# Two attention layers with gating, residuals and norms over 1024 tokens

A Trainium2 kernel in Tile, and a series of changes to it. Each change is traced through the code, then its result is given.

The kernel runs two layers over 1024 tokens, and most matrix products use high and low halves through `mm3`. Layer B's attention walks `w`, four steps to a head and eight to a pair: `full` scores two 128-row tiles, `expo` takes exponentials, `turned` transposes them, `high` and `low` split the transposes, and `values` and `output` follow two steps later. Work for later pairs (`b_qk`, `b_turn`, `b_weights`) is issued between these steps. Tiles share pools: `G` with 33 slots, `H` with 14, single slots in `BS`, and PSUM tags "t" with four and "s" with two. Inside `layer_b_attention`, `ORDERED` keeps PE, SP, Activation and DVE in written order, while semaphores and slot releases order the engines against each other.

## The inputs

The reference program's inputs, by name, type and shape:

~~~text
x: float32 [1, 1024, 1024]
c: float32 [1, 1024]
rel_bias: float32 [32, 18]
ada_w: float32 [2, 1024, 3072]
ada_b: float32 [2, 3072]
ln_g: float32 [2, 1024]
ln_b: float32 [2, 1024]
a_w_in: float32 [1, 1024, 4608]
a_w_out: float32 [1, 1152, 1024]
b_w_in: float32 [1, 1024, 1440]
b_q_norm: float32 [1, 256]
b_w_uq: float32 [1, 256, 1536]
b_kv_norm: float32 [1, 128]
b_w_ukv: float32 [1, 128, 2048]
b_w_out: float32 [1, 1024, 1024]
~~~

## The kernel

This version passes the check below. Parts that the changes do not touch are left out, as marked.

~~~python
import itertools
import math
import numpy as np
import concourse.bass as bass
import concourse.tile as tile
from concourse import mybir
F32 = mybir.dt.float32
F32R = mybir.dt.float32r
AF = mybir.ActivationFunctionType
ALU = mybir.AluOpType
AX = mybir.AxisListType
PSUM = bass.MemoryType.PSUM
DRAM = bass.MemoryType.DRAM
P = 128
S = 1024
D = 1024
NK = D // P
NPAIR_A = 9
NPAIR_B = 8
ALPHA = math.sqrt(2.0)
NEG = -1e30
MAX_F = 3.0e38
SHARE = (7, 5, 7, 7, 7, 7, 7, 7)
ZEROS = (10, 2, 4, 4)
AHEAD = 1.08
HALVES = (slice(0, 512), slice(512, 1024))
LAST = (slice(0, 512), slice(512, 768), slice(768, 1024))
FIXED = {mybir.EngineType.PE, mybir.EngineType.SP}
ORDERED = FIXED | {mybir.EngineType.Activation, mybir.EngineType.DVE}
def f32(ap):
    return ap.bitcast(F32)
def weave(*gens):
    live = [[g, 0.0, float(total)] for g, total in gens]
    while live:
        it = min(live, key=lambda e: e[1] / e[2])
        try:
            it[1] += next(it[0])
        except StopIteration:
            live.remove(it)
def steps(gen, n):
    for _ in itertools.islice(gen, n):
        yield 1.0
def chain(*gens):
    for g in gens:
        yield from g
class Trunk:
    def __init__(self, nc, tc, A, out):
        self.nc, self.tc, self.A, self.out = nc, tc, A, out
        self.n = 0
        self.bias = {}
    def nm(self, s):
        self.n += 1
        return f"{s}_{self.n}"
    def gt(self, dt=F32, name="g", shape=(P, 1024)):
        return self.G.tile(list(shape), dt, tag="g", name=self.nm(name))
    def ht(self, dt=F32, name="h", shape=(P, 1024)):
        return self.H.tile(list(shape), dt, tag="h", name=self.nm(name))
    def bank(self, name="b"):
        return self.PS.tile([P, 512], F32, tag="b", name=self.nm(name))
    def mm3(self, out, wh, wl, xh, xl, start, stop):
        mm = self.nc.tensor.matmul
        mm(out, wh, xh, start=start, stop=False)
        mm(out, wh, xl, start=False, stop=False)
        mm(out, wl, xh, start=False, stop=stop)
    def w_load(self, src, width=1024):
        t = self.gt(F32, "wraw")
        self.nc.sync.dma_start(t[:, :width], src)
        return t
    def w_split(self, raw, width=1024, lo_engine=None):
        h, l = self.gt(F32R, "wh"), self.gt(F32R, "wl")
        self.nc.scalar.activation(h[:, :width], raw[:, :width], AF.Copy)
        (lo_engine or self.nc.gpsimd).tensor_tensor(l[:, :width], raw[:, :width], f32(h[:, :width]), op=ALU.subtract)
        return h, l
    def run(self):
        nc, tc, A = self.nc, self.tc, self.A
        with tc.tile_pool(name="C", bufs=1) as self.C, tc.tile_pool(name="G", bufs=33) as self.G, tc.tile_pool(
            name="DR", bufs=1, space=DRAM
        ) as self.DR:
            self.PS_cm = tc.tile_pool(name="PS", bufs=8, space=PSUM)
            self.PS = self.PS_cm.__enter__()
            self.PB_cm = tc.tile_pool(name="PB", bufs=1, space=PSUM)
            with tc.tile_pool(name="KP", bufs=1) as self.KP:
# ... lines 83 to 87 left out
            with tc.manual_schedule(engines=FIXED):
                with tc.tile_pool(name="M", bufs=1) as self.M, tc.tile_pool(name="H", bufs=14) as self.H, tc.tile_pool(
                    name="BS", bufs=1
                ) as self.BS:
                    self.layer_a_gate()
                    self.b_in = self.layer_b_in()
                    self.layer_a_out()
                    for _ in self.b_in:
                        pass
                    with tc.manual_schedule(engines=ORDERED):
                        self.layer_b_attention()
                    self.layer_b_out()
                    self.PB_cm.__exit__(None, None, None)
    def consts(self):
        nc, A = self.nc, self.A
        C = self.C
        self.ident = C.tile([P, P], F32, name="ident")
        self.ones = C.tile([P, 1], F32, name="ones")
        nc.gpsimd.memset(self.ones, 1.0)
        self.ones_r = C.tile([P, P], F32R, name="ones_r")
        self.eps = C.tile([P, 2], F32, name="eps")
        nc.gpsimd.memset(self.eps[:, 0:1], 1e-5)
        nc.gpsimd.memset(self.eps[:, 1:2], 1e-6)
        self.sc = C.tile([P, NK], F32, name="sc")
        self.bcol = C.tile([P, NK, 2], F32, name="bcol")
        self.mcol = C.tile([P, NK, 2], F32, name="mcol")
        self.bcol1 = C.tile([P, 4, NK], F32, name="bcol1")
        self.mcol1 = C.tile([P, 2, NK], F32, name="mcol1")
        self.stat = [C.tile([P, 2, 6, 8], F32, name=f"stat{g}") for g in range(3)]
    def startup(self):
        nc, A, KP = self.nc, self.A, self.KP
        sync = nc.sync
        zt = self.gt(F32R, "zeros")
        nc.vector.memset(f32(zt)[:, 0:640], 0.0)
        pz = self.bank("pz")
        def zeros(n):
            for _ in range(n):
                nc.tensor.matmul(pz, zt[:, 0:P], zt[:, P : P + 512], start=True, stop=True)
# ... lines 126 to 128 left out
        def load_ada(dd):
            t = [self.gt(F32, "ada") for _ in range(2)]
            for j in range(2):
                sync.dma_start(t[j], A["ada_ss0"][dd, :, j * 1024 : (j + 1) * 1024])
            return t
        def load_x(dd, parts=(slice(0, 1024),)):
            t = self.gt(F32, "xc")
            for sl in parts:
                sync.dma_start(t[:, sl], A["xt"][dd][:, sl])
            return t
        def load_d(dd):
            adas[dd], xcs[dd] = load_ada(dd), load_x(dd)
# ... lines 141 to 153 left out
        self.a_queue, self.a_ready, self.a_cur, self.a_next = {}, {}, 2, 3
        self.uh, self.ul = [None] * NK, [None] * NK
        acc_psum = [None] * 3
        accs, pms = {}, {}
        def mod_acc(dd):
            w = [adas[dd][k // 4][:, (k % 4) * 256 : (k % 4) * 256 + 256] for k in range(8)]
            n = SHARE[dd]
            a = KP.tile([P, 256], F32, tag="ot", bufs=3, name=self.nm("acc"))
# ... lines 162 to 175 left out
        def mod_col(dd):
            pm = pms.pop(dd)
            for j in range(2):
                nc.scalar.activation(
                    self.mcol[:, dd, j : j + 1], pm[:, j : j + 1], AF.Identity, bias=self.bcol[:, dd, j : j + 1]
                )
# ... lines 182 to 190 left out
        def u_lo(dd, sl=slice(0, 1024)):
            nc.vector.tensor_tensor(self.ul[dd][:, sl], xcs[dd][:, sl], f32(self.uh[dd][:, sl]), op=ALU.subtract)
        def all_of(gen):
            for _ in gen:
                pass
        def in_block(dd, blocks=(0, 1, 2)):
# ... lines 197 to 210 left out
            for b, n, w, u, hf in todo:
# ... lines 212 to 217 left out
                yield 1.0
        def split(b):
            whl.append(self.w_split(raws[b], lo_engine=nc.vector))
        zeros(ZEROS[0])
# ... lines 222 to 268 left out
    def bias_load(self):
        nc, A = self.nc, self.A
        rb = self.KP.tile([33, P], F32, name="rb")
        oh = self.KP.tile([33, 3 * 512], F32, tag="vt", bufs=1, name="oh")
# ... lines 273 to 277 left out
        self.lines = self.KP.tile([96, 512], F32, name="lines")
        self.lines_d = [self.DR.tile([6, 512], F32, name=f"lines_d{g}") for g in range(3)]
    def bias_line(self, g, copy=True):
        rb, oh = self.bias_in
        pl = self.pl[g] = self.bank("pl")
        self.nc.tensor.matmul(pl, rb, oh[:, g * 512 : g * 512 + 512], start=True, stop=True)
        if copy:
            self.bias_copy(g)
    def bias_copy(self, g):
        rows = slice(32 * g, 32 * g + 6)
        self.nc.scalar.copy(self.lines[rows, :], self.pl.pop(g)[rows, :])
    def bias_write(self, g):
        self.nc.gpsimd.dma_start(self.lines_d[g], self.lines[32 * g : 32 * g + 6, :])
    def bias_tile(self, head):
# ... lines 292 to 295 left out
        bt = self.KP.tile([P, 3, 256], F32, tag="bias", bufs=2, name=self.nm("bias"))
# ... lines 297 to 307 left out
    def a_prefetch(self, b):
        if self.a_next <= b and self.a_next < self.A["wa"].shape[0]:
            self.a_queue[self.a_next] = self.w_load(self.A["wa"][self.a_next])
            self.a_next += 1
    def a_dest(self, p):
        g = p // 3
        d = {}
        if g < 2:
            d["qh"], d["ql"] = [self.gt(F32R, "qh") for _ in range(2)], self.gt(F32R, "ql")
            d["k"] = [self.KP.tile([P, 1152], F32R, tag=f"k{e}", bufs=2, name=self.nm("k")) for e in range(2)]
            d["vT"] = self.KP.tile([P, 1152], F32, tag="vT", bufs=1, name=self.nm("vT"))
# ... lines 319 to 322 left out
        else:
            d["q"] = self.gt(F32, "q2")
            d["k"] = self.KP.tile([P, 1152], F32, tag="k0", bufs=2, name=self.nm("k2"))
            d["vT"] = self.KP.tile([P, 1152], F32, tag="vT", bufs=1, name=self.nm("vT2"))
        return d
    def a_view(self, t, g, hf, pad):
        if g == 0:
            return t[:, pad + hf * 512 : pad + hf * 512 + 512]
        if g == 1:
            return t[:, 0:1024].rearrange("p (r j) -> p r j", r=4)[:, :, hf * 128 : hf * 128 + 128]
        return t[:, 0:1024].rearrange("p (i j) -> p i j", i=8)[:, :, hf * 64 : hf * 64 + 64]
    def a_evac(self, kind, p, d, hf, ps):
        nc = self.nc
        g = p // 3
# ... lines 337 to 362 left out
    def a_vtok(self, p, d):
# ... lines 364 to 367 left out
        d["vt"] = self.KP.tile(shape, dt, tag="vt", bufs=1, name=self.nm("vt"))
# ... lines 369 to 383 left out
    def a_proj(self, p):
        d = self.a_dst[p] = self.a_dest(p)
        for kind in "qkv":
            for hf, ps, cost in self.a_block():
                if ps is not None:
                    self.a_evac(kind, p, d, hf, ps)
                yield cost
# ... lines 391 to 410 left out
    def a_units(self, p):
        g = p // 3
        return 4 if g < 2 else 2
    def zero_padded(self, dt):
        z = [
            [self.KP.tile([P, 256], dt, tag=f"zq{e}{i}", bufs=1, name=self.nm("zq" + "fr"[dt == F32R])) for i in range(2)]
# ... lines 417 to 422 left out
    def a_attn(self, p):
# ... lines 424 to 431 left out
        stage = self.zq
        def staged(i):
            e, up = i // 4, i % 4
            own = slice(64 * e, 64 * e + 64)
            src = (d["ql"] if g < 2 else d["q"])[own, up * 256 : up * 256 + 256]
            nc.gpsimd.tensor_copy(stage[e][i % 2][own, :], f32(src) if g < 2 else src)
        def front(i):
# ... lines 439 to 444 left out
            sb = self.KP.tile([P, 512], F32, tag="sb", bufs=3, name=self.nm("sb"))
# ... lines 446 to 473 left out
        def middle(i):
# ... lines 475 to 479 left out
            if g == 2:
                h = self.KP.tile([P, 256], F32, tag="ot", bufs=3, name=self.nm("pt2"))
# ... lines 482 to 495 left out
        def back(i):
# ... lines 497 to 526 left out
            if up % 2 == 1:
# ... lines 528 to 540 left out
                else:
                    tmp = self.KP.tile([P, 512], F32, tag="ot", bufs=3, name=self.nm("ot"))
# ... lines 543 to 565 left out
    def layer_a_attention(self):
        nc = self.nc
        self.o = {}
        self.rows_d = self.DR.tile([2, 1, 1024], F32, name="rows_d")
        nc.vector.tensor_copy(self.ones_r, self.ones.to_broadcast([P, P]))
        self.pt0 = []
        for i in range(2):
            self.pt0.append([self.KP.tile([P, 1024], F32R, name=f"pt0{x}{i}") for x in "hl"])
# ... lines 574 to 589 left out
    def a_early_gates(self, n):
        for b in range(n):
            t = self.early[b] = self.gt(F32, "graw")
            for hf, ps, cost in self.a_block():
                if ps is not None:
                    self.nc.scalar.copy(t[:, hf * 512 : hf * 512 + 512], ps)
                yield cost
    def merge_lines(self):
        nc = self.nc
        X, Y = self.ht(F32, "X"), self.ht(F32, "Y")
        part = lambda t, i, n=1: t[0:48, i * P : (i + n) * P]
        stat_d = self.DR.tile([2, 2, 48, P], F32, name="stat_d")
        self.f_d = self.DR.tile([3, 6, 1024], F32, name="f_d")
# ... lines 603 to 624 left out
        V = nc.vector
        def got(s, g):
            t = part(X, 3 * s + g)
            return t if g == 0 else t.rearrange("p (r j) -> p j r", j=32 if g == 1 else 16)
        def put(i, g):
            t = part(Y, i)
            return t if g == 0 else t.rearrange("p (j r) -> p j r", j=32 if g == 1 else 16)
# ... lines 632 to 645 left out
    def factors(self, b):
        t = self.fs[b] = self.ht(F32, "f")
        for e in range(2):
            h = 2 * (b % 3) + e
            self.nc.sync.dma_start(t[64 * e : 64 * e + 64, :], self.f_d[b // 3, h : h + 1, :].to_broadcast([64, 1024]))
    def y_block(self, b):
        nc = self.nc
        if b + 2 < NPAIR_A:
            self.factors(b + 2)
        o = self.o[b]
        nc.vector.tensor_tensor(o, o, self.fs.pop(b), op=ALU.mult)
        nc.gpsimd.tensor_tensor(o, o, self.gs.pop(b), op=ALU.mult)
# ... lines 658 to 660 left out
        def load(s):
            if s < len(jobs):
                r, hf, k = jobs[s]
                nc.sync.dma_start(slots[s % 3], A["ada_row"][r, k, :, hf * 512 : hf * 512 + 512])
# ... lines 665 to 697 left out
    def ada_first(self):
        t = [self.KP.tile([P, 1152], F32, tag="k1", bufs=2, name=self.nm("ada")) for _ in range(2)]
        slots = [t[0][:, 512:1024], t[1][:, 0:512], t[1][:, 512:1024]]
        h, l = self.pt0[0][0][:, 0:512], self.pt0[0][1][:, 0:512]
        row = lambda: self.KP.tile([P, 512], F32, tag="ot", bufs=3, name=self.nm("row"))
        return self.ada_rows(range(3), t[0][:, 0:512], slots, h, l, self.bank, row)
    def ada_last(self):
        t = [self.gt(F32, "ada") for _ in range(3)]
        hl = self.gt(F32R, "adhl")
        slots = [t[1][:, 0:512], t[1][:, 512:1024], t[2][:, 0:512]]
        return self.ada_rows(
            (3,), t[0][:, 0:512], slots, hl[:, 0:512], hl[:, 512:1024], self.mbank, lambda: t[0][:, 512:1024]
        )
    def ada_row(self, r):
        t = self.ht(F32, "row")
        self.nc.sync.dma_start(t, self.rows_d[r].to_broadcast([P, 1024]))
        return t
    def ln_row(self, i):
        t = self.ht(F32, "lnrow")
        self.nc.sync.dma_start(t, self.A["ln"][i : i + 1, :].to_broadcast([P, 1024]))
        return t
# ... lines 719 to 736 left out
    def layer_a_out(self):
# ... lines 738 to 740 left out
        self.xn_d = self.DR.tile([8, P, 1024], F32, name="xn_d")
        raws, hl, yts, xr = {}, {}, {}, {}
        self.modulation_cols()
        def fetch(w):
            if w < 2 * n:
                raws[w] = self.w_load(A["wo_a"][w % n])
# ... lines 747 to 753 left out
        def residual(t):
            xr[t] = self.gt(F32, "xr")
            nc.sync.dma_start(xr[t], A["x"][t * P : t * P + P, :])
# ... lines 757 to 764 left out
        def gated(i, t):
            z = self.gt(F32, "z")
            for hf in range(2):
                ns = slice(hf * 512, hf * 512 + 512)
                nc.vector.tensor_tensor(z[:, ns], ps[i][hf], gate[:, ns], op=ALU.mult)
            self.waiting.append(self.a_norm(t, z, xr.pop(t)))
        fetch(0)
        fetch(1)
# ... lines 773 to 812 left out
    def a_banks(self):
        return [[self.bank("po") for _ in range(2)] for _ in range(4)]
    def modulation_cols(self):
        V = self.nc.vector
# ... lines 817 to 822 left out
    def pump(self, n=1):
        for _ in range(n):
            self.pumped += 1
            if self.waiting and self.pumped % 2 == 1:
                self.active.append(self.waiting.pop(0))
            for g in list(self.active):
                if next(g, None) is None:
                    self.active.remove(g)
    def norm_stages(self, z, other, a, eps):
        nc = self.nc
        mv = self.M.tile([P, 6], F32, tag="mv", bufs=5, name=self.nm("mv"))
# ... lines 834 to 844 left out
    def a_norm(self, i, z, xr):
        nc = self.nc
        yield from self.norm_stages(z, xr, ALPHA, self.eps[:, 0:1])
        nc.gpsimd.dma_start(self.xn_d[i], z)
        self.u1[i] = z
# ... lines 850 to 859 left out
    def layer_b_in(self):
        nc, A = self.nc, self.A
        wl = self.wl
        nb = self.M.tile([P, 512], F32, tag="rden", bufs=2, name="normb")[:, 0:384]
        nc.sync.dma_start(nb, A["bnorm"].to_broadcast([P, 384]))
        nc.vector.tensor_scalar(nb[:, 0:256], nb[:, 0:256], 96.0**-0.5, None, op0=ALU.mult)
        ktab = self.M.tile([P, 512], F32, tag="rden", bufs=2, name="ktab")
        ktab = ktab[:, 0:256].rearrange("p (i a c) -> p i a c", i=8, a=2)
        nc.sync.dma_start(ktab, A["ktab"])
        U = [[(self.gt(F32R, "u1h"), self.gt(F32R, "u1l")) for _ in range(2)] for _ in range(4)]
        self.lat = [(self.gt(F32R, "lath"), self.gt(F32R, "latl")) for _ in range(3)]
        self.kb = [[self.ht(F32R, "kb") for _ in range(2)] for _ in range(2)]
        self.kr = self.M.tile([P, 512], F32R, name="kr")
# ... lines 873 to 892 left out
        def latents(i):
# ... lines 894 to 900 left out
            ss = self.M.tile([P, 4], F32, tag="ss", bufs=2, name=self.nm("ss"))
            tmp = self.M.tile([P, 64], F32, tag="krt", bufs=1, name=self.nm("krt"))
# ... lines 903 to 921 left out
        def latents_t(i):
            t, c = ln[i % 2], i * P
            pt = self.bank("plt")
            for j in range(4):
                nc.tensor.transpose(pt[:, j * P : j * P + P], t[:, j * P : j * P + P], self.ident)
            dst = [(h[:, c : c + P], l[:, c : c + P], slice(0, P), j) for j, (h, l) in enumerate(self.lat)]
            for h, l, rows, j in dst:
                src = pt[rows, j * P : j * P + P]
                nc.scalar.copy(h, src)
                nc.vector.tensor_tensor(l, src, f32(h), op=ALU.subtract)
            sl = slice((i % 4) * P, (i % 4) * P + P)
            for rows in ((slice(0, P),) if i < 4 else (slice(32, 64), slice(96, 128))):
                nc.scalar.copy(self.kr[rows, sl], pt[rows, 3 * P : 4 * P])
            nc.vector.tensor_tensor(
                self.kb[0][1][64:96, c : c + P], pt[32:64, 3 * P : 4 * P], f32(self.kr[32:64, sl]), op=ALU.subtract
            )
        transposes(0, (0, 1))
# ... lines 939 to 954 left out
        latents_t(6)
        self.wu, self.wv, self.q, self.gT, self.rope_d = {}, {}, {}, [], {}
        def gate(b, hf, bank):
            if hf == 0:
                self.gT.append(self.gt(F32, "gT"))
            h, l = ready[b]
            ps = bank("pg")
            for kb in range(NK):
                ks = slice(kb * P, kb * P + P)
                uh, ul = (t[:, (kb % 2) * 512 : (kb % 2) * 512 + 512] for t in U[kb // 2][hf])
                self.mm3(ps, h[:, ks], l[:, ks], uh, ul, kb == 0, kb == NK - 1)
                if 2 <= b <= 4 and kb % 2:
                    next(gate1, None)
                yield 648.0
            nc.scalar.activation(self.gT[b][:, hf * 512 : hf * 512 + 512], ps, AF.Silu)
        gate1 = None
        for b in range(8):
            if b + 2 < 8:
                gq[b + 2] = self.bw_load(b + 2)
            first = gate(b, 0, self.bank if b < 2 else self.mbank)
            if b < 7:
                for _ in first:
                    pass
            else:
                weave((first, 5184.0), (self.b_turn_first(), 2600.0))
            if b == 0:
                latents_t(7)
            if b + 1 < 8:
                ready[b + 1] = self.bw_split(gq.pop(b + 1))
            if b < 6:
                for _ in gate(b, 1, self.bank if b < 2 else self.mbank):
                    pass
            if b == 1:
                self.PS_cm.__exit__(None, None, None)
                self.PB = self.PB_cm.__enter__()
            if b == 0:
                self.kb.append([self.ht(F32R, "kb") for _ in range(2)])
                self.b_rope_rows()
            if b == 1:
                gate1 = self.ada_last()
            if b == 2:
                self.wuraw = {}
                self.b_wload(0)
                self.b_weights(0)
                self.b_tab()
        for _ in gate1:
            pass
        weave((chain(gate(6, 1, self.mbank), gate(7, 1, self.mbank)), 10368.0), (self.b_qk_first(), 4500.0))
    def bw_load(self, b):
        t = self.ht(F32, "wgraw")
        self.nc.sync.dma_start(t, self.A["wg_b"][b])
        return t
    def bw_split(self, raw):
        h, l = self.ht(F32R, "wgh"), self.ht(F32R, "wgl")
        self.nc.scalar.activation(h, raw, AF.Copy)
        self.nc.gpsimd.tensor_tensor(l, raw, f32(h), op=ALU.subtract)
        return h, l
    def b_wload(self, p):
        if p >= NPAIR_B:
            return
        A, BS = self.A, self.BS
        raw = BS.tile([P, 640], F32, tag="wuraw", bufs=1, name=self.nm("wuraw"))
        n = 384 if p % 2 else 640
        self.nc.sync.dma_start(raw[:, 0:n], A["wu_o" if p % 2 else "wu_e"][p // 2])
        rv = None
        if p % 2 == 0:
            rv = BS.tile([P, 256], F32, tag="wvraw", bufs=1, name=self.nm("wvraw"))
            self.nc.sync.dma_start(rv, A["wv"][p // 2])
        self.wuraw[p] = raw, rv, n
    def b_weights(self, p):
        nc, BS = self.nc, self.BS
        raw, rv, n = self.wuraw.pop(p)
        h = BS.tile([P, 640], F32R, tag="wuh", bufs=1, name=self.nm("wuh"))
        l = BS.tile([P, 640], F32R, tag="wul", bufs=1, name=self.nm("wul"))
        nc.scalar.activation(h[:, 0:n], raw[:, 0:n], AF.Copy)
        nc.gpsimd.tensor_tensor(l[:, 0:n], raw[:, 0:n], f32(h[:, 0:n]), op=ALU.subtract)
        self.wu[p] = (h, l)
        if rv is not None:
            h = BS.tile([P, 256], F32R, tag="wvh", bufs=1, name=self.nm("wvh"))
            l = BS.tile([P, 256], F32R, tag="wvl", bufs=1, name=self.nm("wvl"))
            nc.scalar.activation(h, rv, AF.Copy)
            nc.gpsimd.tensor_tensor(l, rv, f32(h), op=ALU.subtract)
            self.wv[p // 2] = (h, l)
        self.b_wload(p + 1)
    def b_v(self, quad, j):
        nc = self.nc
        h, l = self.wv[quad]
        if j == 0:
            self.vq[quad] = []
        elif j == 3:
            self.wv.pop(quad)
        ch, cl = self.lat[2]
        ps = self.mbank()
        for n in range(2):
            ts = slice((2 * j + n) * P, (2 * j + n) * P + P)
            self.mm3(ps[:, n * 256 : n * 256 + 256], ch[:, ts], cl[:, ts], h, l, True, True)
        def split():
            t = self.gt(F32R, "vq")
            self.vq[quad].append(t)
            t = t.rearrange("p (a q c) -> p a q c", a=4, c=64)
            src = ps.rearrange("p (a e c) -> p a e c", a=4, e=2)
            hi, lo = t[:, :, 0:4:3, :], t[:, :, 1:3, :]
            nc.scalar.copy(hi, src)
            nc.vector.tensor_tensor(lo, src, f32(hi), op=ALU.subtract)
        return split
    def b_rope_rows(self):
        dma, first = self.nc.gpsimd.dma_start, self.kb[0][1]
        for j in range(2):
            dma(first[96:128, j * 512 : j * 512 + 512], self.kr[32 * j : 32 * j + 32, :])
        for n in (1, 2):
            dma(self.kb[n][1][64:128, :], first[64:128, :])
    def b_product(self, w, c, sl):
        h, l = w
        ps = self.mbank()
        for kb in range(2):
            ws = slice(c + kb * P, c + kb * P + P)
            self.mm3(ps, h[:, ws], l[:, ws], self.lat[kb][0][:, sl], self.lat[kb][1][:, sl], kb == 0, kb == 1)
        return ps
    def b_tab(self):
        self.cs = self.ht(F32, "cs")
        self.nc.sync.dma_start(self.cs, self.A["qtab"])
    def b_rope_store(self, rd, ab, sl, engine):
        nc = self.nc
        hl = self.ht(F32R, "rope")
        nc.scalar.activation(hl[:, 0:512], ab[:, 0:512], AF.Copy)
        engine.tensor_tensor(hl[:, 512:1024], ab[:, 0:512], f32(hl[:, 0:512]), op=ALU.subtract)
        for a in range(2):
            for x in range(2):
                nc.sync.dma_start(rd[:, x, a, :, sl], f32(hl[64 * a : 64 * a + 64, x * 512 : x * 512 + 512]))
    def b_rope_rows_d(self, p):
        rd = self.rope_d[p] = self.rope_d[p + 1] = self.DR.tile([4, 2, 2, 16, 1024], F32, name=f"rope_d{p}")
        return rd
    def b_turn_first(self):
        V = self.nc.vector
        rd = self.b_rope_rows_d(0)
        for hf in range(2):
            sl = slice(hf * 512, hf * 512 + 512)
            ps = self.b_product(self.wu[0], 384, sl)
            yield 1300.0
            ab = self.ht(F32, "ab")
            cos, sin = self.cs[0:64, sl], self.cs[64:128, sl]
            for a in range(2):
                x, y = slice(64 * a, 64 * a + 64), slice(64 - 64 * a, 128 - 64 * a)
                V.tensor_tensor(ab[x, 0:512], ps[x, :], cos, op=ALU.mult)
                V.tensor_tensor(ab[y, 512:1024], ps[x, :], sin, op=ALU.mult)
            yield 0.0
            for rows, op in ((slice(0, 64), ALU.subtract), (slice(64, 128), ALU.add)):
                V.tensor_tensor(ab[rows, 0:512], ab[rows, 0:512], ab[rows, 512:1024], op=op)
            yield 0.0
            self.b_rope_store(rd, ab, sl, V)
    def b_tabs(self):
        self.tabs = [self.gt(F32, "tab") for _ in range(2)]
        for i, t in enumerate(self.tabs):
            for a in range(2):
                self.nc.sync.dma_start(t[64 * a : 64 * a + 64, :], self.A["qtab"][64 * i : 64 * i + 64, :])
    def b_turn(self, p, hf):
        nc = self.nc
        if hf == 0:
            self.b_rope_rows_d(p)
        sl = slice(hf * 512, hf * 512 + 512)
        ps = self.b_product(self.wu[p], 384, sl)
        ab = []
        def turn():
            t = self.ht(F32, "ab")
            for i in range(2):
                nc.vector.tensor_tensor(t[:, i * 512 : i * 512 + 512], ps, self.tabs[i][:, sl], op=ALU.mult)
            if hf:
                self.tabs = None
            w = self.ht(F32, "absw")
            for a in range(2):
                nc.sync.dma_start(w[64 * a : 64 * a + 64, 0:512], t[64 - 64 * a : 128 - 64 * a, 512:1024])
            for rows, op in ((slice(0, 64), ALU.subtract), (slice(64, 128), ALU.add)):
                nc.gpsimd.tensor_tensor(t[rows, 0:512], t[rows, 0:512], w[rows, 0:512], op=op)
            ab.append(t)
        def store():
            self.b_rope_store(self.rope_d[p], ab.pop(), sl, nc.gpsimd)
        return turn, store
    def b_heads(self, p):
        self.heads = [(self.gt(F32R, "q"), self.gt(F32R, "q"), self.kb[(2 * p + e) % 3]) for e in range(2)]
    def b_rotary(self, p):
        nc = self.nc
        third = (self.ht if p else self.gt)(F32R, "q3")
        rd = self.rope_d.pop(p)
        for e, (qa, qb, k) in enumerate(self.heads):
            rows = rd[2 * (p % 2) + e]
            nc.sync.dma_start(f32(qb[64:128, :]), rows.rearrange("x a c t -> (x a c) t"))
            q3 = third[:, e * 512 : e * 512 + 512]
            for g in range(4):
                src = rows[0].rearrange("a c (i z t) -> (a c) i z t", z=2, t=P)[:, :, g // 2, :]
                nc.sync.dma_start(f32(q3[32 * g : 32 * g + 32, :]).rearrange("p (i t) -> p i t", t=P), src)
            self.q[2 * p + e] = (qa, qb, q3)
    def b_qk(self, p, kind, hf):
        nc = self.nc
        w = h, l = self.wu[p]
        sl = slice(hf * 512, hf * 512 + 512)
        heads = self.heads
        up, down = slice(0, 64), slice(64, 128)
        if kind == "q":
            ps = self.b_product(w, 0, sl)
            places = [(((qa, up), (qb, up)), ((qa, down),)) for qa, qb, k in heads]
        else:
            ps = self.mbank()
            ch, cl = self.lat[2]
            self.mm3(ps, h[:, 256:384], l[:, 256:384], ch[:, sl], cl[:, sl], True, True)
            places = [(((k[0], up), (k[0], down)), ((k[1], up),)) for qa, qb, k in heads]
        def staged():
            hl = self.ht(F32R, "hl")
            nc.scalar.copy(hl[:, 0:512], ps)
            nc.vector.tensor_tensor(hl[:, 512:1024], ps, f32(hl[:, 0:512]), op=ALU.subtract)
            for x in range(2):
                for e in range(2):
                    src = f32(hl[64 * e : 64 * e + 64, x * 512 : x * 512 + 512])
                    for t, rows in places[e][x]:
                        nc.sync.dma_start(f32(t[rows, sl]), src)
        def direct():
            for e in range(2):
                src = ps[64 * e : 64 * e + 64, :]
                for t, rows in places[e][0]:
                    nc.scalar.copy(t[rows, sl], src)
            for e in range(2):
                (t, rows), = places[e][1]
                h, hr = places[e][0][0]
                nc.vector.tensor_tensor(t[rows, sl], ps[64 * e : 64 * e + 64, :], f32(h[hr, sl]), op=ALU.subtract)
        return staged if p else direct
    def b_qk_first(self):
        self.b_heads(0)
        self.b_rotary(0)
        for hf in range(2):
            for kind, cost in (("q", 1300.0), ("k", 650.0)):
                split = self.b_qk(0, kind, hf)
                yield cost
                split()
                yield 0.0
    def mbank(self, name="m"):
        return self.PB.tile([P, 512], F32, tag="t", bufs=4, name=self.nm(name))
    def layer_b_attention(self):
        nc = self.nc
        st, dens, rden = {}, {}, {}
        den_d = self.DR.tile([32, 512], F32, name="den_d")
        def full(w, a):
            hd, t = w // 4, 2 * (w % 4)
            (qa, qb, q3), k = self.q[hd], self.kb[hd % 3]
            ts = slice((t + a) * P, (t + a) * P + P)
            for n, (q, kk) in enumerate(((qa, k[0]), (qb, k[1]))):
                for j in range(2):
                    ks = slice(j * 512, j * 512 + 512)
                    nc.tensor.matmul(sc[w][a][:, ks], q[:, ts], kk[:, ks], start=n == a == 0, stop=n == a == 1)
            if a and w % 4 == 3:
                self.q.pop(hd)
        def small(w):
# ... lines 1205 to 1213 left out
        def maximum(w, a):
            m = mx[w, a] = self.M.tile([P, 4], F32, tag="mb", bufs=4, name=self.nm("mb"))
            nc.vector.tensor_reduce(m[:, 0:1], sc[w][a], axis=AX.X, op=ALU.max, negate=True)
        def expo(w, a):
            hd, t = w // 4, 2 * (w % 4) + a
            if t == 0:
                dens[hd] = self.M.tile([P, 8], F32, tag="den", bufs=3, name=self.nm("den"))
            pr = prs[w, a] = self.ht(F32, "pr")
            nc.scalar.activation(
                pr, sc[w][a], AF.Exp, bias=mx.pop((w, a))[:, 0:1], accum_out=dens[hd][:, t : t + 1]
# ... lines 1224 to 1226 left out
        def reciprocal(w):
            d = dens[w // 4][:, 2 * (w % 4) - 2 : 2 * (w % 4) + 2]
            nc.vector.reciprocal(d, d)
        def turned(w, a):
            pr = prs.pop((w, a))
            tb[w, a] = []
            for j in range(2):
                t = self.mbank("t")
                for c in range(4):
                    kt = 4 * j + c
                    nc.tensor.transpose(t[:, c * P : c * P + P], pr[:, kt * P : kt * P + P], self.ident)
                tb[w, a].append(t)
        def part(w, a, j, x):
            return pts[w][j][x].rearrange("p (k q) -> p k q", k=4)[:, :, a * P : a * P + P]
        def high(w, a):
            if a == 0:
                pts[w] = [(self.gt(F32R, "pth"), self.gt(F32R, "ptl")) for _ in range(2)]
            for j in range(2):
                nc.scalar.copy(part(w, a, j, 0), tb[w, a][j].rearrange("p (k q) -> p k q", k=4))
        def low(w, a):
            for j, t in enumerate(tb.pop((w, a))):
                src = t.rearrange("p (k q) -> p k q", k=4)
                nc.vector.tensor_tensor(part(w, a, j, 1), src, f32(part(w, a, j, 0)), op=ALU.subtract)
# ... lines 1250 to 1262 left out
        def spread(v, bank):
            hd = v // 2
            t = rden[v] = self.M.tile([P, 512], F32, tag="rden", bufs=2, name=self.nm("rden"))
# ... lines 1266 to 1270 left out
        def output(w):
# ... lines 1272 to 1274 left out
            g = self.gT[hd // 2][mine, t0 : t0 + 256]
            w3 = self.ht(F32, "osum")
            nc.scalar.copy(w3[mine, 0:256], po[other, 0:256])
            if w % 2:
# ... lines 1279 to 1281 left out
        def normalise(v):
            hd = v // 2
            mine = slice(64 * (hd % 2), 64 * (hd % 2) + 64)
            g = self.gT[hd // 2][mine, v % 2 * 512 : v % 2 * 512 + 512]
            nc.gpsimd.tensor_tensor(g, g, rden.pop(v)[mine, :], op=ALU.mult)
# ... lines 1287 to 1290 left out
        for w in range(nw + 2):
            p, r = divmod(w, 8)
            now, old = w < nw, 1 <= w <= nw
            more = p + 1 < NPAIR_B
            if now:
                sc[w] = [self.PB.tile([P, 1024], F32, tag="s", bufs=2, name=self.nm("s")) for _ in range(2)]
# ... lines 1297 to 1309 left out
                full(w, 1)
                maximum(w, 1)
            if old:
                turned(w - 1, 1)
                high(w - 1, 1)
                low(w - 1, 1)
            splits = []
            if p % 2 == 0 and now and r < 2:
                splits += [self.b_v(p // 2, j) for j in (range(4) if w == 0 else () if w == 1 else (2 * r, 2 * r + 1))]
            if more and r == 3:
                self.b_heads(p + 1)
            if more and 3 <= r <= 6:
                splits.append(self.b_qk(p + 1, "kqkq"[r - 3], (r - 3) // 2))
            if more and p % 2 and r in (0, 2):
                turn, store = self.b_turn(p + 1, r // 2)
                splits.append(turn)
                rot.append((w + 1, store))
            late = splits.pop() if w >= 8 and r == 1 and p % 2 == 0 and splits else None
            for f in splits[:2]:
                f()
            if now:
                expo(w, 1)
            for f in splits[2:]:
                f()
            if more and r == 6:
                self.b_rotary(p + 1)
            if w >= 2:
                values(w - 2)
                output(w - 2)
            if late:
                late()
            while rot and rot[0][0] <= w:
                rot.pop(0)[1]()
            if w == 0:
                self.b_weights(1)
            if r == 7 and p + 2 < NPAIR_B:
                self.b_weights(p + 2)
                if p % 2 == 0:
                    self.b_tabs()
            if p == 7:
                if r < 4:
                    self.b_wo_load(r)
                if 1 <= r <= 4:
                    self.b_wo_split(r - 1, nc.gpsimd)
                if r >= 5:
                    self.b_yt(r - 5, 0)
                if r == 7:
                    for b in range(4, 8):
                        self.b_wo_load(b)
            if w == nw:
                self.b_yt(3, 0)
                self.b_rows()
                self.b_out_blocks(0, range(4))
            if w == nw + 1:
                self.b_out_blocks(1, range(4))
            if w >= 5 and w % 2:
                normalise((w - 5) // 2)
        self.b_last = lambda: normalise(31)
    def b_wo_load(self, b):
        raw = self.woraw[b] = self.ht(F32, "woraw")
        self.nc.sync.dma_start(raw, self.A["wo_b"][b])
    def b_wo_split(self, b, lo_engine):
        self.wo[b] = self.w_split(self.woraw.pop(b), lo_engine=lo_engine)
    def b_yt(self, b, hf):
        nc = self.nc
        src = self.gT[b][:, hf * 512 : hf * 512 + 512]
        y = self.yt[b, hf] = self.gt(F32R, "ytb")
        nc.scalar.activation(y[:, 0:512], src, AF.Copy)
        nc.vector.tensor_tensor(y[:, 512:1024], src, f32(y[:, 0:512]), op=ALU.subtract)
    def b_out_blocks(self, i, blocks, pieces=HALVES):
        if i not in self.po:
            if i < 7:
                self.po[i] = self.PB.tile([P, 1024], F32, tag="s", bufs=2, name=self.nm("po"))
            else:
                self.po[i] = [self.mbank("po") for _ in LAST]
        ts = slice((i % 4) * P, (i % 4) * P + P)
        tl = slice(512 + ts.start, 512 + ts.stop)
        for b in blocks:
            h, l = self.wo[b]
            y = self.yt[b, i // 4]
            for ns in pieces:
                ps = self.po[i][:, ns] if i < 7 else self.po[i][LAST.index(ns)][:, 0 : ns.stop - ns.start]
                self.mm3(ps, y[:, ts], y[:, tl], h[:, ns], l[:, ns], b == 0, b == 7)
    def b_rows(self):
        self.row_gate = self.ada_row(1)
        self.row_g = self.ln_row(0)
        self.xs = {0: self.b_x(0)}
    def b_x(self, i):
        t = self.ht(F32, "x1")
        self.nc.sync.dma_start(t, self.xn_d[i])
        return t
    def layer_b_out(self):
        nc = self.nc
        for b in range(4, 8):
            self.b_wo_split(b, nc.gpsimd if b == 6 else nc.vector)
            self.b_yt(b, 0)
        gate, rg, xs = self.row_gate, self.row_g, self.xs
        rb = self.ln_row(1)
        for t in (rg, rb):
            nc.scalar.mul(t, t, ALPHA)
        def x1(i):
            if i not in xs:
                xs[i] = self.b_x(i)
            t = xs[i]
            nc.gpsimd.tensor_tensor(t, t, rg, op=ALU.mult)
            nc.gpsimd.tensor_tensor(t, t, rb, op=ALU.add)
        def finish(i):
            z, x = self.ht(F32, "zb"), xs.pop(i)
            mv = self.M.tile([P, 6], F32, tag="mv", bufs=5, name=self.nm("mv"))
            nc.vector.tensor_tensor(z, self.po.pop(i), gate, op=ALU.mult)
            nc.vector.scalar_tensor_tensor(z, x, 1.0, z, op0=ALU.mult, op1=ALU.add, accum_out=mv[:, 0:1])
            nc.vector.tensor_scalar(mv[:, 1:2], mv[:, 0:1], -1.0 / D, None, op0=ALU.mult)
            yield 1
            nc.scalar.activation(x, z, AF.Square, bias=mv[:, 1:2], accum_out=mv[:, 2:3])
# ... lines 1424 to 1428 left out
        def last(i):
            z, w = self.ht(F32, "zb"), self.ht(F32, "xnb")
            mv = self.M.tile([P, 12], F32, name="mvl")
            c, mean = mv[:, 3:4], mv[:, 4:5]
            x = xs.pop(i)
            def square(n, ns):
                nc.scalar.activation(x[:, ns], z[:, ns], AF.Square, bias=c, accum_out=mv[:, n : n + 1])
            for n, ns in enumerate(LAST):
                self.b_out_blocks(i, range(8), (ns,))
                ps = self.po[i][n][:, 0 : ns.stop - ns.start]
                nc.vector.tensor_tensor(z[:, ns], ps, gate[:, ns], op=ALU.mult)
                nc.vector.scalar_tensor_tensor(
                    z[:, ns], x[:, ns], 1.0, z[:, ns], op0=ALU.mult, op1=ALU.add, accum_out=mv[:, n : n + 1]
                )
                if n == 1:
                    nc.vector.tensor_tensor(mv[:, 0:1], mv[:, 0:1], mv[:, 1:2], op=ALU.add)
                    nc.vector.tensor_scalar(c, mv[:, 0:1], -1.0 / ns.stop, None, op0=ALU.mult)
                    square(5, slice(0, ns.stop))
                    yield 1
            square(6, LAST[-1])
            nc.vector.tensor_scalar(mean, mv[:, 0:1], mv[:, 2:3], -1.0 / D, op0=ALU.add, op1=ALU.mult)
            nc.vector.tensor_tensor(mv[:, 7:8], mean, c, op=ALU.subtract)
            nc.vector.scalar_tensor_tensor(mv[:, 7:8], mv[:, 7:8], -float(D), mv[:, 7:8], op0=ALU.mult, op1=ALU.mult)
            nc.vector.tensor_tensor(mv[:, 7:8], mv[:, 7:8], mv[:, 5:6], op=ALU.add)
            nc.vector.scalar_tensor_tensor(
# ... lines 1454 to 1460 left out
            nc.vector.reciprocal(mv[:, 9:10], mv[:, 8:9])
            for n, ns in enumerate(HALVES):
                nc.vector.scalar_tensor_tensor(w[:, ns], w[:, ns], mv[:, 9:10], lnb[:, ns], op0=ALU.mult, op1=ALU.add)
                (nc.sync, nc.scalar)[n].dma_start(self.out[i * P : i * P + P, ns], w[:, ns])
# ... lines 1465 to 1469 left out
        for i in range(7):
            self.b_out_blocks(i, range(4 if i < 2 else 0, 8))
            if i in (1, 2):
                for b in range(4 * i - 4, 4 * i):
                    self.b_yt(b, 1)
            if i < 6:
                x1(i + 2)
# ... lines 1477 to 1488 left out
def _bucket_onehot():
    oh = np.zeros((33, 3, 512), np.float32)
    for g, (dil, sub) in enumerate(((1, 1), (4, 1), (16, 2))):
        off = np.arange(-255, 257)
        m = off // sub
# ... lines 1494 to 1503 left out
def _arrays(inputs):
    c = np.ascontiguousarray
    I = {k: np.asarray(v) for k, v in inputs.items()}
# ... lines 1507 to 1547 left out
def kernel(**inputs):
# ... lines 1549 to 1552 left out
    A = {k: nc.dram_tensor(k, v.shape, mybir.dt.from_np(v.dtype), kind="ExternalInput").ap() for k, v in arrays.items()}
    out = nc.dram_tensor("out", (S, D), F32, kind="ExternalOutput").ap()
# ... lines 1555 to 1559 left out
~~~

## The check

Each version is built for the chip and then run in the instruction-level simulator with its race detector on. The run must end, and the outputs must be finite and agree with the reference within bounds. A version can fail by a data race (a PSUM bank conflict among them), a semaphore race, a deadlock, NaN or inf, wrong values, a read of memory that it has not written, or a refusal by the build. The simulator fills memory that was never written with NaN and refuses most reads of bytes that still belong to an earlier tile. Tile gives a tile its slot at its first write; tiles of one tag take their slots in the order in which the code first writes them, while other ready work may be reordered; a deadlock over slots is found when the kernel is built.

## Change 1, to the kernel above

~~~diff
--- before.py
+++ after.py
@@ -96,7 +96,7 @@
                         pass
                     with tc.manual_schedule(engines=ORDERED):
                         self.layer_b_attention()
-                    self.layer_b_out()
+                        self.layer_b_out()
                     self.PB_cm.__exit__(None, None, None)
     def consts(self):
         nc, A = self.nc, self.A
@@ -972,7 +972,7 @@
             if b + 2 < 8:
                 gq[b + 2] = self.bw_load(b + 2)
             first = gate(b, 0, self.bank if b < 2 else self.mbank)
-            if b < 7:
+            if b != 6:
                 for _ in first:
                     pass
             else:
@@ -993,13 +993,14 @@
             if b == 1:
                 gate1 = self.ada_last()
             if b == 2:
-                self.wuraw = {}
+                self.wuraw, self.wvraw = {}, {}
                 self.b_wload(0)
                 self.b_weights(0)
+                self.b_vweights(0)
                 self.b_tab()
         for _ in gate1:
             pass
-        weave((chain(gate(6, 1, self.mbank), gate(7, 1, self.mbank)), 10368.0), (self.b_qk_first(), 4500.0))
+        weave((chain(gate(6, 1, self.mbank), gate(7, 1, self.mbank)), 10368.0), (self.b_qk_first(), 4000.0))
     def bw_load(self, b):
         t = self.ht(F32, "wgraw")
         self.nc.sync.dma_start(t, self.A["wg_b"][b])
@@ -1030,12 +1031,16 @@
         nc.gpsimd.tensor_tensor(l[:, 0:n], raw[:, 0:n], f32(h[:, 0:n]), op=ALU.subtract)
         self.wu[p] = (h, l)
         if rv is not None:
-            h = BS.tile([P, 256], F32R, tag="wvh", bufs=1, name=self.nm("wvh"))
-            l = BS.tile([P, 256], F32R, tag="wvl", bufs=1, name=self.nm("wvl"))
-            nc.scalar.activation(h, rv, AF.Copy)
-            nc.gpsimd.tensor_tensor(l, rv, f32(h), op=ALU.subtract)
-            self.wv[p // 2] = (h, l)
+            self.wvraw[p // 2] = rv
         self.b_wload(p + 1)
+    def b_vweights(self, quad):
+        nc, BS = self.nc, self.BS
+        rv = self.wvraw.pop(quad)
+        h = BS.tile([P, 256], F32R, tag="wvh", bufs=1, name=self.nm("wvh"))
+        l = BS.tile([P, 256], F32R, tag="wvl", bufs=1, name=self.nm("wvl"))
+        nc.scalar.activation(h, rv, AF.Copy)
+        nc.gpsimd.tensor_tensor(l, rv, f32(h), op=ALU.subtract)
+        self.wv[quad] = (h, l)
     def b_v(self, quad, j):
         nc = self.nc
         h, l = self.wv[quad]
@@ -1102,11 +1107,14 @@
                 V.tensor_tensor(ab[rows, 0:512], ab[rows, 0:512], ab[rows, 512:1024], op=op)
             yield 0.0
             self.b_rope_store(rd, ab, sl, V)
-    def b_tabs(self):
-        self.tabs = [self.gt(F32, "tab") for _ in range(2)]
-        for i, t in enumerate(self.tabs):
+    def b_tabs(self, hf):
+        t = self.tabs[hf] = self.gt(F32, "tab")
+        for i in range(2):
             for a in range(2):
-                self.nc.sync.dma_start(t[64 * a : 64 * a + 64, :], self.A["qtab"][64 * i : 64 * i + 64, :])
+                self.nc.sync.dma_start(
+                    t[64 * a : 64 * a + 64, i * 512 : i * 512 + 512],
+                    self.A["qtab"][64 * i : 64 * i + 64, hf * 512 : hf * 512 + 512],
+                )
     def b_turn(self, p, hf):
         nc = self.nc
         if hf == 0:
@@ -1115,12 +1123,11 @@
         ps = self.b_product(self.wu[p], 384, sl)
         ab = []
         def turn():
-            t = self.ht(F32, "ab")
+            t, tab = self.ht(F32, "ab"), self.tabs.pop(hf)
             for i in range(2):
-                nc.vector.tensor_tensor(t[:, i * 512 : i * 512 + 512], ps, self.tabs[i][:, sl], op=ALU.mult)
-            if hf:
-                self.tabs = None
-            w = self.ht(F32, "absw")
+                part = slice(i * 512, i * 512 + 512)
+                nc.vector.tensor_tensor(t[:, part], ps, tab[:, part], op=ALU.mult)
+            w = self.gt(F32, "absw")
             for a in range(2):
                 nc.sync.dma_start(w[64 * a : 64 * a + 64, 0:512], t[64 - 64 * a : 128 - 64 * a, 512:1024])
             for rows, op in ((slice(0, 64), ALU.subtract), (slice(64, 128), ALU.add)):
@@ -1179,12 +1186,11 @@
     def b_qk_first(self):
         self.b_heads(0)
         self.b_rotary(0)
-        for hf in range(2):
-            for kind, cost in (("q", 1300.0), ("k", 650.0)):
-                split = self.b_qk(0, kind, hf)
-                yield cost
-                split()
-                yield 0.0
+        for kind, hf, cost in (("k", 0, 650.0), ("k", 1, 650.0), ("q", 0, 1300.0)):
+            split = self.b_qk(0, kind, hf)
+            yield cost
+            split()
+            yield 0.0
     def mbank(self, name="m"):
         return self.PB.tile([P, 512], F32, tag="t", bufs=4, name=self.nm(name))
     def layer_b_attention(self):
@@ -1313,15 +1319,22 @@
                 turned(w - 1, 1)
                 high(w - 1, 1)
                 low(w - 1, 1)
+            if r == 7 and p % 2 == 0 and p + 2 < NPAIR_B:
+                self.tabs = {}
+                self.b_tabs(0)
+            if r == 0 and p % 2 and more:
+                self.b_tabs(1)
             splits = []
             if p % 2 == 0 and now and r < 2:
                 splits += [self.b_v(p // 2, j) for j in (range(4) if w == 0 else () if w == 1 else (2 * r, 2 * r + 1))]
+            if w == 1:
+                splits.append(self.b_qk(0, "q", 1))
             if more and r == 3:
                 self.b_heads(p + 1)
             if more and 3 <= r <= 6:
                 splits.append(self.b_qk(p + 1, "kqkq"[r - 3], (r - 3) // 2))
-            if more and p % 2 and r in (0, 2):
-                turn, store = self.b_turn(p + 1, r // 2)
+            if more and p % 2 and r in (1, 2):
+                turn, store = self.b_turn(p + 1, r - 1)
                 splits.append(turn)
                 rot.append((w + 1, store))
             late = splits.pop() if w >= 8 and r == 1 and p % 2 == 0 and splits else None
@@ -1344,8 +1357,8 @@
                 self.b_weights(1)
             if r == 7 and p + 2 < NPAIR_B:
                 self.b_weights(p + 2)
-                if p % 2 == 0:
-                    self.b_tabs()
+            if r == 5 and p % 2 and more:
+                self.b_vweights((p + 1) // 2)
             if p == 7:
                 if r < 4:
                     self.b_wo_load(r)
~~~

The change moves pair 0's second query half to `w == 1`, separates `b_vweights` from `b_weights`, loads the tables by half, and orders `layer_b_out`. Two things are to be checked: whether each `wvraw` tile is split by `b_vweights` before `b_wload` refills its slot, and whether `wu[0]` still owns `wuh` and `wul` when `b_qk(0, "q", 1)` reads them.

`b_vweights(0)` follows `b_weights(0)` directly, before `b_wload(2)` refills `wvraw` at `w == 0`. Later, `b_weights` stores the raw tile at `w` 7, 23 and 39. `b_vweights` splits it at `r == 5` of odd pairs, `w` 13, 29 and 45. The refills `b_wload(4)` and `b_wload(6)` come at `w` 15 and 31. Each split precedes its refill.

`self.b_weights(1)` still closes the pass of `w == 0`. Its activation writes a new `wuh` tile, and the tag has one slot, owned by `wu[0]`. `b_qk(0, "q", 1)` at `w == 1` reads `wu[0]` after that, so the activation waits for its matmuls.

Those matmuls need a bank of tag "t". `turned(0, 0)` and `turned(0, 1)`, earlier on PE, hold all four. The copies of `high(0, a)` that begin to free them stand on Activation behind the blocked write. Activation waits for PE, PE for a bank, and the bank for Activation. Pair 1's `wuraw` stays unread, so `b_wload(2)` is held as well, and nothing in this circle can move.

Verdict: it deadlocks.

Result: the version deadlocked.

~~~text
DeadlockException: Deadlock detected!
Tile wuraw_981_6779 (needed by I-6780, InstDMACopy from kernel.py::1019) is waiting for a slot of tag 'wuraw' of pool 'BS' (bufs=1); all of that tag's slots are held by wuraw_918_6293.
Tile wuh_979_6775 (needed by I-6777, InstActivation from kernel.py::1030) is waiting for a slot of tag 'wuh' of pool 'BS' (bufs=1); all of that tag's slots are held by wuh_916_6289.
Tile m_996_6835 (needed by I-6836, InstMatmult from kernel.py::62) is waiting for a slot of tag 't' of pool 'PB' (bufs=4); all of that tag's slots are held by t_985_6793, t_986_6798, t_994_6821, t_995_6826.
If the tiles on a line above must be live at the same time, raise bufs= for their tag or give some of them another tag.
  line 1568, in kernel: with tile.TileContext(nc, schedule_with_timeline_sim=True) as tc:
~~~

## Change 2, to the kernel above

~~~diff
--- before.py
+++ after.py
@@ -96,7 +96,7 @@
                         pass
                     with tc.manual_schedule(engines=ORDERED):
                         self.layer_b_attention()
-                    self.layer_b_out()
+                        self.layer_b_out()
                     self.PB_cm.__exit__(None, None, None)
     def consts(self):
         nc, A = self.nc, self.A
@@ -972,7 +972,7 @@
             if b + 2 < 8:
                 gq[b + 2] = self.bw_load(b + 2)
             first = gate(b, 0, self.bank if b < 2 else self.mbank)
-            if b < 7:
+            if b != 6:
                 for _ in first:
                     pass
             else:
@@ -993,13 +993,14 @@
             if b == 1:
                 gate1 = self.ada_last()
             if b == 2:
-                self.wuraw = {}
+                self.wuraw, self.wvraw = {}, {}
                 self.b_wload(0)
                 self.b_weights(0)
+                self.b_vweights(0)
                 self.b_tab()
         for _ in gate1:
             pass
-        weave((chain(gate(6, 1, self.mbank), gate(7, 1, self.mbank)), 10368.0), (self.b_qk_first(), 4500.0))
+        weave((chain(gate(6, 1, self.mbank), gate(7, 1, self.mbank)), 10368.0), (self.b_qk_first(), 4000.0))
     def bw_load(self, b):
         t = self.ht(F32, "wgraw")
         self.nc.sync.dma_start(t, self.A["wg_b"][b])
@@ -1030,12 +1031,16 @@
         nc.gpsimd.tensor_tensor(l[:, 0:n], raw[:, 0:n], f32(h[:, 0:n]), op=ALU.subtract)
         self.wu[p] = (h, l)
         if rv is not None:
-            h = BS.tile([P, 256], F32R, tag="wvh", bufs=1, name=self.nm("wvh"))
-            l = BS.tile([P, 256], F32R, tag="wvl", bufs=1, name=self.nm("wvl"))
-            nc.scalar.activation(h, rv, AF.Copy)
-            nc.gpsimd.tensor_tensor(l, rv, f32(h), op=ALU.subtract)
-            self.wv[p // 2] = (h, l)
+            self.wvraw[p // 2] = rv
         self.b_wload(p + 1)
+    def b_vweights(self, quad):
+        nc, BS = self.nc, self.BS
+        rv = self.wvraw.pop(quad)
+        h = BS.tile([P, 256], F32R, tag="wvh", bufs=1, name=self.nm("wvh"))
+        l = BS.tile([P, 256], F32R, tag="wvl", bufs=1, name=self.nm("wvl"))
+        nc.scalar.activation(h, rv, AF.Copy)
+        nc.gpsimd.tensor_tensor(l, rv, f32(h), op=ALU.subtract)
+        self.wv[quad] = (h, l)
     def b_v(self, quad, j):
         nc = self.nc
         h, l = self.wv[quad]
@@ -1102,11 +1107,14 @@
                 V.tensor_tensor(ab[rows, 0:512], ab[rows, 0:512], ab[rows, 512:1024], op=op)
             yield 0.0
             self.b_rope_store(rd, ab, sl, V)
-    def b_tabs(self):
-        self.tabs = [self.gt(F32, "tab") for _ in range(2)]
-        for i, t in enumerate(self.tabs):
+    def b_tabs(self, hf):
+        t = self.tabs[hf] = self.gt(F32, "tab")
+        for i in range(2):
             for a in range(2):
-                self.nc.sync.dma_start(t[64 * a : 64 * a + 64, :], self.A["qtab"][64 * i : 64 * i + 64, :])
+                self.nc.sync.dma_start(
+                    t[64 * a : 64 * a + 64, i * 512 : i * 512 + 512],
+                    self.A["qtab"][64 * i : 64 * i + 64, hf * 512 : hf * 512 + 512],
+                )
     def b_turn(self, p, hf):
         nc = self.nc
         if hf == 0:
@@ -1115,12 +1123,11 @@
         ps = self.b_product(self.wu[p], 384, sl)
         ab = []
         def turn():
-            t = self.ht(F32, "ab")
+            t, tab = self.ht(F32, "ab"), self.tabs.pop(hf)
             for i in range(2):
-                nc.vector.tensor_tensor(t[:, i * 512 : i * 512 + 512], ps, self.tabs[i][:, sl], op=ALU.mult)
-            if hf:
-                self.tabs = None
-            w = self.ht(F32, "absw")
+                part = slice(i * 512, i * 512 + 512)
+                nc.vector.tensor_tensor(t[:, part], ps, tab[:, part], op=ALU.mult)
+            w = self.gt(F32, "absw")
             for a in range(2):
                 nc.sync.dma_start(w[64 * a : 64 * a + 64, 0:512], t[64 - 64 * a : 128 - 64 * a, 512:1024])
             for rows, op in ((slice(0, 64), ALU.subtract), (slice(64, 128), ALU.add)):
@@ -1175,16 +1182,15 @@
                 (t, rows), = places[e][1]
                 h, hr = places[e][0][0]
                 nc.vector.tensor_tensor(t[rows, sl], ps[64 * e : 64 * e + 64, :], f32(h[hr, sl]), op=ALU.subtract)
-        return staged if p else direct
+        return staged if p or (kind, hf) == ("q", 1) else direct
     def b_qk_first(self):
         self.b_heads(0)
         self.b_rotary(0)
-        for hf in range(2):
-            for kind, cost in (("q", 1300.0), ("k", 650.0)):
-                split = self.b_qk(0, kind, hf)
-                yield cost
-                split()
-                yield 0.0
+        for kind, hf, cost in (("k", 0, 650.0), ("k", 1, 650.0), ("q", 0, 1300.0)):
+            split = self.b_qk(0, kind, hf)
+            yield cost
+            split()
+            yield 0.0
     def mbank(self, name="m"):
         return self.PB.tile([P, 512], F32, tag="t", bufs=4, name=self.nm(name))
     def layer_b_attention(self):
@@ -1313,15 +1319,22 @@
                 turned(w - 1, 1)
                 high(w - 1, 1)
                 low(w - 1, 1)
+            if r == 7 and p % 2 == 0 and p + 2 < NPAIR_B:
+                self.tabs = {}
+                self.b_tabs(0)
+            if r == 0 and p % 2 and more:
+                self.b_tabs(1)
             splits = []
             if p % 2 == 0 and now and r < 2:
                 splits += [self.b_v(p // 2, j) for j in (range(4) if w == 0 else () if w == 1 else (2 * r, 2 * r + 1))]
+            if w == 1:
+                splits.append(self.b_qk(0, "q", 1))
             if more and r == 3:
                 self.b_heads(p + 1)
             if more and 3 <= r <= 6:
                 splits.append(self.b_qk(p + 1, "kqkq"[r - 3], (r - 3) // 2))
-            if more and p % 2 and r in (0, 2):
-                turn, store = self.b_turn(p + 1, r // 2)
+            if more and p % 2 and r in (1, 2):
+                turn, store = self.b_turn(p + 1, r - 1)
                 splits.append(turn)
                 rot.append((w + 1, store))
             late = splits.pop() if w >= 8 and r == 1 and p % 2 == 0 and splits else None
@@ -1340,12 +1353,12 @@
                 late()
             while rot and rot[0][0] <= w:
                 rot.pop(0)[1]()
-            if w == 0:
+            if w == 1:
                 self.b_weights(1)
             if r == 7 and p + 2 < NPAIR_B:
                 self.b_weights(p + 2)
-                if p % 2 == 0:
-                    self.b_tabs()
+            if r == 5 and p % 2 and more:
+                self.b_vweights((p + 1) // 2)
             if p == 7:
                 if r < 4:
                     self.b_wo_load(r)
~~~

The change moves pair 0's second query half to a staged split at `w == 1`, with `b_weights(1)` after it, separates `b_vweights`, halves the tables, and orders `layer_b_out`. Two things are to be checked: whether `b_qk(0, "q", 1)` reads `wu[0]` before `b_weights(1)` takes `wuh` and `wul`, and whether its stores reach `qa` and `qb` before `full(2, a)` reads them.

At `w == 1`, `splits.append(self.b_qk(0, "q", 1))` issues the matmuls of `b_product` at once, reading `wu[0]`. `self.b_weights(1)` stands later in the same pass. On Activation its write of the single `wuh` slot follows the copies of `high(0, 0)` and `high(0, 1)`, which read the four "t" banks that the transposes filled. The product therefore gets its bank from work written earlier, and the slot wait points only backwards. `wu[1]` is first read by `b_qk(1, "k", 0)` at `w == 3`.

`staged` makes six SP transfers into columns 512:1024: for each head, the high part to rows 0:64 of `qa` and `qb`, the low part to rows 64:128 of `qa`. `b_rotary(0)` wrote rows 64:128 of `qb`. `full(0, a)` and `full(1, a)` read only columns 0:512, written in `b_qk_first`. `full(2, a)` starts at column 512, is written after the transfers and waits for their completion. The Trainium skill, "DMA: Bandwidth & Descriptors", states that the full increment of 16 means all data has landed. Both places hold.

Verdict: it passes the check.

Result: the version passed the check.

## Change 3, on top of change 2

~~~diff
--- before.py
+++ after.py
@@ -1327,14 +1327,12 @@
             splits = []
             if p % 2 == 0 and now and r < 2:
                 splits += [self.b_v(p // 2, j) for j in (range(4) if w == 0 else () if w == 1 else (2 * r, 2 * r + 1))]
-            if w == 1:
-                splits.append(self.b_qk(0, "q", 1))
             if more and r == 3:
                 self.b_heads(p + 1)
             if more and 3 <= r <= 6:
                 splits.append(self.b_qk(p + 1, "kqkq"[r - 3], (r - 3) // 2))
-            if more and p % 2 and r in (1, 2):
-                turn, store = self.b_turn(p + 1, r - 1)
+            if more and p % 2 and r in (0, 2):
+                turn, store = self.b_turn(p + 1, r // 2)
                 splits.append(turn)
                 rot.append((w + 1, store))
             late = splits.pop() if w >= 8 and r == 1 and p % 2 == 0 and splits else None
~~~

The change removes the `b_qk(0, "q", 1)` split at `w == 1` and moves the two `b_turn` calls of odd pairs from `r` 1 and 2 to 0 and 2. Two things are to be checked: whether `self.tabs` holds the half that each `turn` pops, and whether columns 512:1024 of pair 0's `qa` and `qb` are written before `full(2, a)` reads them.

`b_tabs(0)` fills `self.tabs[0]` at `r == 7` of an even pair, one pass before `b_turn(p + 1, 0)` at `r == 0`. `b_tabs(1)` stands before `splits = []` in the pass of `r == 0`, and `b_turn(p + 1, 1)` follows at `r == 2`. Each `self.tabs.pop(hf)` finds its half, and the stores at `r` 1 and 3 precede `b_rotary(p + 1)`.

`b_qk_first` issues three products for pair 0: ("k", 0), ("k", 1) and ("q", 0). The query product writes columns 0:512 of `qa` and of rows 0:64 of `qb`. `b_rotary(0)` adds only rows 64:128 of `qb`, and the `third` tile. In the loop `b_qk` takes `p + 1`, so pair 0 never appears there once the `w == 1` call is gone.

`full(2, 0)` has `t` equal to 4, and its first matmul reads `qa` columns 512:640. Nothing has written them since `qa` took its `G` slot, so the bytes are still those of an earlier tile. The read is refused, and a chip would score stale data.

Verdict: it reads memory that it has not written, or goes out of bounds.

Result: the version read memory that it had not written, or went out of bounds.

~~~text
RuntimeError: Attempt to read data for sbuf tensor q_955_6613 (id: 621) accessed memory that's potentially conflicting with
  - u1l_807_5387 (line 55, 
~~~

## Change 4, on top of change 2

~~~diff
--- before.py
+++ after.py
@@ -1182,15 +1182,16 @@
                 (t, rows), = places[e][1]
                 h, hr = places[e][0][0]
                 nc.vector.tensor_tensor(t[rows, sl], ps[64 * e : 64 * e + 64, :], f32(h[hr, sl]), op=ALU.subtract)
-        return staged if p or (kind, hf) == ("q", 1) else direct
+        return staged if p else direct
     def b_qk_first(self):
         self.b_heads(0)
         self.b_rotary(0)
-        for kind, hf, cost in (("k", 0, 650.0), ("k", 1, 650.0), ("q", 0, 1300.0)):
-            split = self.b_qk(0, kind, hf)
-            yield cost
-            split()
-            yield 0.0
+        for hf in range(2):
+            for kind, cost in (("q", 1300.0), ("k", 650.0)):
+                split = self.b_qk(0, kind, hf)
+                yield cost
+                split()
+                yield 0.0
     def mbank(self, name="m"):
         return self.PB.tile([P, 512], F32, tag="t", bufs=4, name=self.nm(name))
     def layer_b_attention(self):
@@ -1373,6 +1374,10 @@
                 self.b_yt(3, 0)
                 self.b_rows()
                 self.b_out_blocks(0, range(4))
+                for b in (4, 5):
+                    self.b_wo_split(b, nc.vector)
+                    if b == 4:
+                        self.b_yt(b, 0)
             if w == nw + 1:
                 self.b_out_blocks(1, range(4))
             if w >= 5 and w % 2:
@@ -1413,8 +1418,9 @@
         return t
     def layer_b_out(self):
         nc = self.nc
-        for b in range(4, 8):
-            self.b_wo_split(b, nc.gpsimd if b == 6 else nc.vector)
+        for b in range(5, 8):
+            if b > 5:
+                self.b_wo_split(b, nc.gpsimd if b == 6 else nc.vector)
             self.b_yt(b, 0)
         gate, rg, xs = self.row_gate, self.row_g, self.xs
         rb = self.ln_row(1)
@@ -1457,6 +1463,7 @@
                     nc.vector.tensor_tensor(mv[:, 0:1], mv[:, 0:1], mv[:, 1:2], op=ALU.add)
                     nc.vector.tensor_scalar(c, mv[:, 0:1], -1.0 / ns.stop, None, op0=ALU.mult)
                     square(5, slice(0, ns.stop))
+                elif n == 0:
                     yield 1
             square(6, LAST[-1])
             nc.vector.tensor_scalar(mean, mv[:, 0:1], mv[:, 2:3], -1.0 / D, op0=ALU.add, op1=ALU.mult)
~~~

The change restores all four products in `b_qk_first`, makes pair 0 always `direct`, splits output weights 4 and 5 at `w == nw`, and moves the `yield` in `last`. Two things are to be checked: whether `G`'s 33 slots admit the earlier `wh`, `wl` and `ytb` tiles, and whether the second `b_qk(0, "q", 1)`, at `w == 1`, leaves `qa` and `qb` correct for `full`.

At `w == nw`, which is 64, `full(63, 1)` has popped the last `q` tiles and `values(62)` is already written. The `G` tiles still needed are eight `gT`, four `vq`, four `pth` and `ptl` of `w` 63, eight `wh` and `wl` of blocks 0 to 3, and four `ytb`: 28. Two splits and `b_yt(4, 0)` add five, giving 33 of 33. The tiles that make room have their last uses written earlier, so no wait points forward. `layer_b_out` adds seven after `values(63)` frees eight, giving 32. `woraw[4]` and `woraw[5]` were loaded at `w` 63.

`b_qk_first` now writes both halves of `qa` and `qb`. The product at `w == 1` takes the same `wu[0]`, before `self.b_weights(1)` in that pass, and the same `lat` tiles. `self.heads` is still pair 0's, since `b_heads(1)` comes at `r == 3`. `direct` rewrites columns 512:1024 with equal values. `full(0, a)` and `full(1, a)` read columns 0:512, and `full(2, a)` is written afterwards. Both places hold.

Verdict: it passes the check.

Result: the version passed the check.

## Change 5, on top of change 4

~~~diff
--- before.py
+++ after.py
@@ -1374,10 +1374,6 @@
                 self.b_yt(3, 0)
                 self.b_rows()
                 self.b_out_blocks(0, range(4))
-                for b in (4, 5):
-                    self.b_wo_split(b, nc.vector)
-                    if b == 4:
-                        self.b_yt(b, 0)
             if w == nw + 1:
                 self.b_out_blocks(1, range(4))
             if w >= 5 and w % 2:
@@ -1418,9 +1414,8 @@
         return t
     def layer_b_out(self):
         nc = self.nc
-        for b in range(5, 8):
-            if b > 5:
-                self.b_wo_split(b, nc.gpsimd if b == 6 else nc.vector)
+        for b in range(4, 8):
+            self.b_wo_split(b, nc.gpsimd if b == 6 else nc.vector)
             self.b_yt(b, 0)
         gate, rg, xs = self.row_gate, self.row_g, self.xs
         rb = self.ln_row(1)
@@ -1463,7 +1458,6 @@
                     nc.vector.tensor_tensor(mv[:, 0:1], mv[:, 0:1], mv[:, 1:2], op=ALU.add)
                     nc.vector.tensor_scalar(c, mv[:, 0:1], -1.0 / ns.stop, None, op0=ALU.mult)
                     square(5, slice(0, ns.stop))
-                elif n == 0:
                     yield 1
             square(6, LAST[-1])
             nc.vector.tensor_scalar(mean, mv[:, 0:1], mv[:, 2:3], -1.0 / D, op0=ALU.add, op1=ALU.mult)
~~~

The change returns the splits of output weights 4 and 5 and `b_yt(4, 0)` to `layer_b_out`, and puts the `yield` of `last` back under `n == 1`. Two things are to be checked: whether every `wo[b]` and `yt[b, 0]` exists before `b_out_blocks` uses blocks 4 to 7, and whether `woraw` tiles held until then leave `H` slots for the tiles written in between.

`wo[0]` to `wo[3]` come from `self.b_wo_split(r - 1, nc.gpsimd)` at `r` 1 to 4 of pair 7. `yt[0, 0]` to `yt[2, 0]` come at `r` 5 to 7, and `b_yt(3, 0)` at `w == nw`. The two calls with `range(4)` in the attention loop use only those. `layer_b_out` opens with `for b in range(4, 8):`, which makes `wo[b]` and `yt[b, 0]` for all four. Only then does `self.b_out_blocks(i, range(4 if i < 2 else 0, 8))` use blocks 4 to 7. The raws it pops were loaded at `w` 63.

Between that load and the splits the four `woraw` tiles stay in `H`. At `w == 64` there are also two `pr` tiles of `w` 63, one `w3` in `output`, the row gate, the norm row and `xs[0]`: ten of 14. Head 15's two `kb` tiles and the pair's `third` would make 13. In `layer_b_out` the splits read all four raws before `rb = self.ln_row(1)` takes a slot. No write waits for a later release.

Verdict: it passes the check.

Result: the version passed the check.

## Change 6, on top of change 2

~~~diff
--- before.py
+++ after.py
@@ -1123,11 +1123,12 @@
         ps = self.b_product(self.wu[p], 384, sl)
         ab = []
         def turn():
-            t, tab = self.ht(F32, "ab"), self.tabs.pop(hf)
+            t = self.ht(F32, "ab")
             for i in range(2):
-                part = slice(i * 512, i * 512 + 512)
-                nc.vector.tensor_tensor(t[:, part], ps, tab[:, part], op=ALU.mult)
-            w = self.gt(F32, "absw")
+                nc.vector.tensor_tensor(t[:, i * 512 : i * 512 + 512], ps, self.tabs[i][:, sl], op=ALU.mult)
+            if hf:
+                self.tabs = None
+            w = self.ht(F32, "absw")
             for a in range(2):
                 nc.sync.dma_start(w[64 * a : 64 * a + 64, 0:512], t[64 - 64 * a : 128 - 64 * a, 512:1024])
             for rows, op in ((slice(0, 64), ALU.subtract), (slice(64, 128), ALU.add)):
~~~

The change makes `turn` read `self.tabs[i][:, sl]`, clear `self.tabs` after the second half, and take `absw` from pool `H` instead of `G`. Two things are to be checked: whether `self.tabs[i][:, sl]`, as `b_tabs(hf)` fills it, holds table `i` for token half `hf`, and whether `H`'s 14 slots admit `absw` in the written order without a deadlock.

`b_tabs(hf)` writes one tile per token half: columns 0:512 of `self.tabs[hf]` hold table 0 and columns 512:1024 hold table 1, both for half `hf`. `turn` now indexes by table: `self.tabs[i][:, sl]`. Both tiles exist by `r == 1`, so the read succeeds. For `hf` 0, `self.tabs[1][:, 0:512]` is table 0 of half 1, where table 1 of half 0 is meant. For `hf` 1, `self.tabs[0][:, 512:1024]` is table 1 of half 0, where table 0 of half 1 is meant. One of the two products in each half is taken with the wrong factors.

For `absw`, take `w == 10`: six `kb` tiles, the pair's `third`, one `pr`, two `ab` and `absw` make 11. The second `pr`, `w3` and the `rope` tile bring 14 of 14, and every tile left behind has its last reader written earlier. `H` admits the order.

The wrong turns are stored in `rope_d` by `b_turn` for pairs 2, 4 and 6, each also serving the next pair. Heads 4 to 15 therefore score with misrotated queries, and the output is wrong.

Verdict: it gives wrong values.

Result: the version gave wrong values.

~~~text
output 0 (1, 1024, 1024): relative error 7.284e-01 (under 2e-2 is asked for); farthest at (0, 383, 816): 0.08899695426225662 for 8.522573471069336
~~~
